# A change to a kernel

A Trainium2 kernel in Tile for eight cores. Each change is traced through the code before it is run; then its result is given, and at the end why.

## The inputs

From the reference program:

~~~python
D_MODEL = 1024
BATCH = 1
SEQ = 512
DEPTH = 1
MIX_WIDTH = D_MODEL
FOURIER_WIDTH = MIX_WIDTH // 2
N_FOURIER_GROUPS = 4
FOURIER_GROUP = FOURIER_WIDTH // N_FOURIER_GROUPS
N_DIFF_HEADS = 4
DIFF_V_DIM = (MIX_WIDTH - FOURIER_WIDTH) // N_DIFF_HEADS
DIFF_QK_DIM = DIFF_V_DIM // 2
Q_WIDTH = N_DIFF_HEADS * 2 * DIFF_QK_DIM
V_WIDTH = N_DIFF_HEADS * DIFF_V_DIM
IN_COLS = FOURIER_WIDTH + 2 * Q_WIDTH + V_WIDTH
Q_BLOCK = 128
N_BUCKETS = 32
MAX_DISTANCE = 128
N_EXPERTS = 32
TOP_K = 4
D_FF = D_MODEL
SWIGLU_ALPHA = 1.702
SWIGLU_LIMIT = 7.0
MOE_BLOCK = 128
EPS = 1e-6
kernel_name = "hybrid_fourier_diffattn_moe_block"
_drawn_inputs = setup_float32
def setup_float32(seed: int = 0) -> dict:
    key = jax.random.key(0)
    ks = jax.random.split(key, 24)
    f32 = jnp.float32
    L, D = DEPTH, D_MODEL
    nrm = lambda k, shape, s: jax.random.normal(k, shape, f32) * s
    return {
        "x": nrm(ks[0], (BATCH, SEQ, D), 1.0),
        "c": nrm(ks[1], (BATCH, D), 1.0),
        "w_ada": nrm(ks[2], (L, D, 6 * D), D ** -0.5),
        "b_ada": nrm(ks[3], (L, 6 * D), 0.1),
        "g_mix": 1.0 + nrm(ks[4], (L, D), 0.05),
        "w_in": nrm(ks[5], (L, D, IN_COLS), D ** -0.5),
        "w_fourier": nrm(ks[6], (L, N_FOURIER_GROUPS, FOURIER_GROUP, FOURIER_GROUP), FOURIER_GROUP ** -0.5),
        "q_norm_g": 1.0 + nrm(ks[7], (L, DIFF_QK_DIM), 0.05),
        "k_norm_g": 1.0 + nrm(ks[8], (L, DIFF_QK_DIM), 0.05),
        "lambda_q1": nrm(ks[9], (L, DIFF_QK_DIM), 0.1),
        "lambda_k1": nrm(ks[10], (L, DIFF_QK_DIM), 0.1),
        "lambda_q2": nrm(ks[11], (L, DIFF_QK_DIM), 0.1),
        "lambda_k2": nrm(ks[12], (L, DIFF_QK_DIM), 0.1),
        "g_subln": 1.0 + nrm(ks[13], (L, DIFF_V_DIM), 0.05),
        "w_out": nrm(ks[14], (L, MIX_WIDTH, D), MIX_WIDTH ** -0.5),
        "rel_bias": nrm(ks[15], (N_BUCKETS, N_DIFF_HEADS), 0.5),
        "g_ffn": 1.0 + nrm(ks[16], (L, D), 0.05),
        "w_router": nrm(ks[17], (L, D, N_EXPERTS), D ** -0.5),
        "b_router": nrm(ks[18], (L, N_EXPERTS), 0.01),
        "w1": nrm(ks[19], (L, N_EXPERTS, D, 2 * D_FF), D ** -0.5),
        "b1": nrm(ks[20], (L, N_EXPERTS, 2 * D_FF), 0.02),
        "w2": nrm(ks[21], (L, N_EXPERTS, D_FF, D), D_FF ** -0.5),
        "b2": nrm(ks[22], (L, N_EXPERTS, D), 0.02),
    }
def setup_float32(seed=0):
    import zlib
    import numpy as np
    out = dict(_drawn_inputs(seed))
    spreads = {}
    factors = {'q_norm_g': 4.398,
     'k_norm_g': 4.345,
     'lambda_q1': 24.9,
     'lambda_k1': 31.008,
     'lambda_k2': 33.04,
     'b_router': 3.31,
     'b1': 6.949,
     'b2': 8.0,
     'lambda_q2': 8.0}
    for name, (base, spread) in spreads.items():
        noise = np.random.default_rng([zlib.crc32(name.encode()), seed]).standard_normal(out[name].shape)
        drawn = base * np.exp(spread * noise) if base else spread * noise
        out[name] = __import__('jax').numpy.asarray(drawn.astype(out[name].dtype))
    for name, factor in factors.items():
        out[name] = (out[name] * factor).astype(out[name].dtype)
    return out
def setup_inputs():
    return {k: jnp.asarray(v).astype(jnp.bfloat16) for k, v in setup_float32(0).items()}
~~~

## The kernel

This version passes the check below. Parts that the changes do not touch are left out, as marked.

~~~python
import math
import ml_dtypes
import numpy as np
import concourse.bass as bass
from concourse import mybir
BF = mybir.dt.bfloat16
F32 = mybir.dt.float32
F32R = mybir.dt.float32r
I32 = mybir.dt.int32
ALU = mybir.AluOpType
ACTF = mybir.ActivationFunctionType
AX = mybir.AxisListType
# ... lines 13 to 15 left out
NBF = ml_dtypes.bfloat16
# ... lines 17 to 21 left out
def _bucket(rel):
    nb, max_exact = 16, 8
    n = np.abs(rel)
    nf = np.maximum(n, 1).astype(np.float32)
    lg = np.log(nf / np.float32(max_exact)).astype(np.float32)
    large = max_exact + (lg / np.float32(math.log(128 / max_exact)) * np.float32(nb - max_exact)).astype(np.int32)
    large = np.minimum(large, nb - 1)
    return np.where(rel > 0, nb, 0) + np.where(n < max_exact, n, large)
def _consts():
    i = np.arange(128)
    ident = np.eye(128)
    flip = ident[::-1]
    upper = (i[:, None] < i[None, :]).astype(np.float32)
    ones = np.ones((128, 128))
    iota = np.broadcast_to(i[None, :], (128, 128))
    th = 2 * np.pi * np.outer(i, i) / 128
    cc = np.cos(th) / math.sqrt(128)
    sc = -np.sin(th) / math.sqrt(128)
    fold = (i[:, None] % 64 == i[None, :] % 64)
    blk = (i[:, None] // 64 == i[None, :] // 64) / 64.0
    tab = np.stack([ident, flip, upper, ones, iota, cc, sc, fold, blk], 1).astype(NBF)
    t = np.arange(512)
    ts = 2 * np.pi * (np.outer(t, t) % 512) / 512
    dft = np.stack([np.cos(ts), np.sin(ts)], 1) / math.sqrt(512)
    rel = np.arange(1024) - 511
    b = _bucket(rel)
    oh = np.zeros((32, 1024), np.float32)
# ... lines 49 to 55 stand in the diff
    asg[:, 32:40] = np.arange(8) / 1024
    asg[:, 40:56] = e.reshape(8, 4)[:, 2:4].reshape(16)
    return tab, dft.astype(NBF), oh.astype(NBF), poh, sel, asg
def kernel(tc, ins, outs):
    nc = tc.nc
    V, A, P, T, SP = nc.vector, nc.scalar, nc.gpsimd, nc.tensor, nc.sync
    tab_np, dft_np, oh_np, poh_np, sel_np, asg_np = _consts()
    c_tab = nc.inline_tensor(tab_np, "c_tab")
    c_dft = nc.inline_tensor(dft_np, "c_dft")
# ... lines 65 to 70 left out
    x, c, w_ada = ins["x"], ins["c"], ins["w_ada"]
    pid = nc.partition_id()
    hd = pid // 2
    half = pid % 2
    ET = mybir.EngineType
    big = tc.alloc_tile_pool(name="big", bufs=1)
    cp = tc.alloc_tile_pool(name="cp", bufs=1)
    ps = tc.alloc_tile_pool(name="ps", bufs=8, space=bass.MemoryType.PSUM)
    def bank(shape, dt=F32, name="b"):
        return ps.tile(shape, dt, name=name, tag="b")
    IDB_t = cp.tile([128, 128], BF, name="idb")
    IDB = IDB_t[:]
    tab = cp.tile([128, 8, 128], BF, name="tab")
    FLIP, UPP, ONB, IOTA, CC, SC, FOLDB, BLKB = (tab[:, j, :] for j in range(8))
# ... lines 85 to 92 stand in the diff
    wrm = cp.tile([128, 128], BF, name="wrm")
    def warm(n):
        wp = bank([128, 128], name="wp")
        for i_ in range(4 * n):
            T.matmul(wp[:], wrm[:], wrm[:], start=True, stop=True)
    KB = 1024
    W1OFF = (0, 48 * KB, 96 * KB)
    W2OFF = (32 * KB, 80 * KB, 128 * KB)
    queue = []
    def at_off(shape, dt, name, kb):
        return big.tile(shape, dt, name=name, offset=kb * KB)
    def ld(out, in_):
        i = SP.dma_start(out=out, in_=in_)
        queue.append(i)
        if len(queue) > LIM:
            tc.add_manual_dep(i.ins, queue[-1 - LIM].ins.name, mybir.DependencyInfo(mybir.DependencyClass.Sync, mybir.DependencyReason.DATA), reason="bound the queue")
        return i
# ... lines 110 to 116 stand in the diff
    def load_w2(eidx, slot):
        w2t = big.tile([128, 8, 1024], BF, name="w2t", offset=W2OFF[slot])
        src2 = ins["w2"][0, bass.ds(eidx, 1)].rearrange("o (k p) f -> p (o k) f", p=128)
        for k in range(0, 8, 2):
# ... lines 121 to 129 stand in the diff
        A.preload_act_table_set("natural_log_exp_and_others")
        c_sb = fp.tile([128, 8], BF, name="c_sb")
        SP.dma_start(out=c_sb[:], in_=c.rearrange("o (p k) -> p (o k)", k=8))
        SP.dma_start(out=IDB, in_=c_tab[:, 0, :])
        wad1 = at_off([128, 8, 256], BF, "wad1", 136)
        wsrc = w_ada[0].rearrange("(p k) f -> p k f", k=8)
        for k in range(0, 8, 4):
            ld(wad1[:, k:k + 4, :], wsrc[:, k:k + 4, bass.ds(pid * 256, 256)])
        xs = at_off([128, 4, 1024], BF, "xs", 112)
        for t in range(4):
            base = (256 - half * 256 if t >= 2 else half * 256) + (t % 2) * 128
            ld(xs[:, t, :], x[0, bass.ds(base, 128), :])
        vrow = fp.tile([67, 128], BF, name="vrow")
        P.dma_start(out=vrow[0:48, :], in_=ins["b_ada"][0].rearrange("(k p) -> k p", p=128))
        P.dma_start(out=vrow[48:56, :], in_=ins["g_mix"][0].rearrange("(k p) -> k p", p=128))
        P.dma_start(out=vrow[56:64, :], in_=ins["g_ffn"][0].rearrange("(k p) -> k p", p=128))
        for j, nm in ((64, "q_norm_g"), (65, "k_norm_g")):
            P.dma_start(out=vrow[j:j + 1, :].rearrange("o (m e) -> o m e", m=2), in_=ins[nm][:, :].unsqueeze(1).broadcast_to([1, 2, 64]))
        P.dma_start(out=vrow[66:67, :], in_=ins["g_subln"][:, :])
        rb = fp.tile([32, 1], BF, name="rb")
        ohs = fp.tile([32, 1024], BF, name="ohs")
        wqb = at_off([128, 8, 4, 128], BF, "wqb", 120)
        wis = ins["w_in"][0].rearrange("(k p) (ty g e) -> p k ty g e", p=128, ty=4, g=4)
        for ty in (2, 1, 3, 0):
            if ty == 1:
                SP.dma_start(out=tab[:], in_=c_tab[:, 1:9, :])
                SP.dma_start(out=rb[:], in_=ins["rel_bias"][:, :])
                SP.dma_start(out=ohs[:], in_=c_oh[:])
            ld(wqb[:, :, ty, :], wis[:, :, ty, bass.ds(hd, 1), :].rearrange("p k o e -> p k (o e)"))
# ... lines 159 to 161 left out
        SP.dma_start(out=wf[:], in_=ins["w_fourier"][0, 0])
        lamv = fp.tile([128, 4, 64], BF, name="lamv")
        for j, nm in enumerate(("lambda_q1", "lambda_k1", "lambda_q2", "lambda_k2")):
            SP.dma_start(out=lamv[:, j, :], in_=ins[nm][:, :].broadcast_to([128, 64]))
        wad2 = fp.tile([128, 8, 512], BF, name="wad2")
        for k in range(0, 8, 2):
            ld(wad2[:, k:k + 2, :], wsrc[:, k:k + 2, bass.ds(2048 + pid * 512, 512)])
        bsl = fp.tile([4, 128], BF, name="bsl")
        SP.dma_start(out=bsl[:], in_=ins["b_ada"][0, bass.ds(2048 + pid * 512, 512)].rearrange("(k p) -> k p", p=128))
        dft = at_off([128, 4, 2, 256], BF, "dft", 140)
        for t in range(4):
            base = (256 - half * 256 if t >= 2 else half * 256) + (t % 2) * 128
            ld(dft[:, t], c_dft[bass.ds(base, 128), :, bass.ds(half * 256, 256)])
        wo = at_off([128, 8, 1024], BF, "wo", 48)
        wos = ins["w_out"][0].rearrange("(k p) d -> p k d", p=128)
        for k in range(8):
            ld(wo[:, k, :], wos[:, k, :])
        wrb = fp.tile([128, 8, 32], BF, name="wrb")
        SP.dma_start(out=wrb[:], in_=ins["w_router"][0].rearrange("(k p) e -> p k e", p=128))
        brb = fp.tile([1, 32], BF, name="brb")
        SP.dma_start(out=brb[:], in_=ins["b_router"][:, :])
        SP.dma_start(out=poh[:], in_=c_pid[bass.ds(pid, 1)].rearrange("o p k -> p (o k)"))
        xo = fp.tile([128, 512], BF, name="xo")
        for dh in range(2):
            for hf in range(2):
                SP.dma_start(out=xo[dh * 64 + hf * 32:dh * 64 + hf * 32 + 32, :], in_=x[0, bass.ds(pid * 32 + hf * 256, 32), dh * 512:(dh + 1) * 512])
        gfb = fp.tile([128, 512], BF, name="gfb")
        for dh in range(2):
# ... lines 190 to 197 stand in the diff
        V.memset(wrm[:], 0.0)
        warm(9)
        V.memset(epsc[:], EPS)
        e2t = fp.tile([2, 128], F32, name="e2t")
        V.memset(e2t[:], EPS)
        V.memset(e2t[0:1, :], 0.0)
        epsr = fp.tile([2, 128], F32R, name="epsr")
        V.tensor_copy(epsr[:], e2t[:])
        onf = fp.tile([1, 128], F32, name="onf")
# ... lines 207 to 212 left out
        A.activation(cf[:], c_sb[:], ACTF.Exp, scale=-1.0)
        V.tensor_scalar(cf[:], cf[:], 1.0, None, ALU.add)
        V.reciprocal(cf[:], cf[:])
        V.tensor_tensor(cf[:], cf[:], c_sb[:], ALU.mult)
        chl = fp.tile([128, 8, 2], BF, name="chl")
        V.tensor_copy(chl[:, :, 0], cf[:])
        V.tensor_tensor(chl[:, :, 1], cf[:], chl[:, :, 0], ALU.subtract)
        def mod_part(wt, nch, name):
            mp = bank([128, nch, 2], name=name)
            for j in range(nch):
                for k in range(8):
                    T.matmul(mp[:, j, :], wt[:, k, j * 128:(j + 1) * 128], chl[:, k, :], start=k == 0, stop=k == 7)
            mine = fp.tile([128, nch], F32, name=name + "m")
            V.tensor_reduce(mine[:], mp[:], AX.X, ALU.add)
# ... lines 227 to 229 left out
        with tc.collective(replica_groups=G8, shared_outs=[mall1[:]], sems=1) as cc:
            n = cc.remote_dma_broadcast_einops(mall1[:], m1[:], remote_sem=cc.sems[0], repeat="R p f -> S p R f")
            cc.wait_inc(cc.sems[0], n, acquire=[mall1[:]])
        ssq = fp.tile([128, 4], F32, name="ssq")
        junk = at_off([128, 2, 1024], BF, "junk", 128)
        V.scalar_tensor_tensor(junk[:, 1, :], xs[:, 0, :], 1.0, xs[:, 0, :], ALU.mult, ALU.mult, accum_out=ssq[:, 0:1])
        for t in range(1, 4):
            A.activation(junk[:, 0, :], xs[:, t, :], ACTF.Square, accum_out=ssq[:, t:t + 1])
        vps = bank([128, 67], BF, name="vps")
        T.transpose(vps[:], vrow[:], IDB[0:67, 0:67])
        xTp = [bank([128, 2, 512], BF, name="xp") for _ in range(4)]
        for t in range(4):
            for k in range(8):
                T.transpose(xTp[k // 2][:, k % 2, t * 128:(t + 1) * 128], xs[:, t, k * 128:(k + 1) * 128], IDB)
# ... lines 244 to 246 left out
        V.tensor_tensor(modT[:], mall1[:].rearrange("p r j -> p (r j)"), vecT[:, 0:16], ALU.add)
        acol = fp.tile([128, 8], F32, name="acol")
        V.scalar_tensor_tensor(acol[:], modT[:, 8:16], 1.0, vecT[:, 48:56], ALU.add, ALU.mult)
# ... lines 250 to 252 left out
        V.tensor_scalar(vecT[:, 64:65], vecT[:, 64:65], 0.125, None, ALU.mult)
        V.tensor_scalar(vecT[:, 66:67], vecT[:, 66:67], 0.8, None, ALU.mult)
        xa = at_off([128, 8, 512], F32R, "xa", 96)
        wq = at_off([128, 8, 4, 128], F32R, "wq", 80)
        warm(5)
        P.tensor_copy(wq[:, 0:4, 2, :], wqb[:, 0:4, 2, :])
        P.tensor_copy(wq[:, 4:8, 2, :], wqb[:, 4:8, 2, :])
        for k in range(8):
            if k in (1, 3, 5):
                A.activation(xa[:, k, :], xTp[k // 2][:, k % 2, :], ACTF.Copy, scale=acol[:, k:k + 1])
            else:
                V.tensor_scalar(xa[:, k, :], xTp[k // 2][:, k % 2, :], acol[:, k:k + 1], None, ALU.mult)
        A.copy(wq[:, :, 1, :], wqb[:, :, 1, :])
        P.tensor_copy(wq[:, :, 3, :], wqb[:, :, 3, :])
        P.tensor_copy(wq[:, :, 0, :], wqb[:, :, 0, :])
# ... lines 268 to 270 left out
        A.activation(lnv[:], ssq[:], ACTF.Ln, scale=1.0 / 1024, bias=epsc[:])
        A.activation(rinv[:], lnv[:], ACTF.Exp, scale=-0.5)
        A.activation(rv[:, :, 0], lnv[:], ACTF.Exp, scale=0.5)
        V.tensor_scalar(rv[:, :, 1], ssq[:], 1.0 / 1024, EPS, ALU.mult, ALU.add)
# ... lines 275 to 278 left out
        V.tensor_copy(idr[:], IDB)
# ... lines 280 to 304 left out
        P.dma_start(out=line_d[:].rearrange("(o n) -> o n", o=1), in_=lsb[:])
# ... lines 306 to 405 left out
        def four1():
            for tt in range(2):
# ... lines 408 to 411 left out
                for j in range(2):
# ... lines 413 to 415 left out
                    else:
                        A.activation(v12[:, t, :], fpz[:, j, :], ACTF.Copy, scale=rinv[:, t:t + 1])
        def four2():
            yfp = bank([128, 256], name="yfp")
# ... lines 420 to 422 left out
            A.copy(mixT[:, 0, :], yfp[:])
# ... lines 424 to 436 left out
        mrp = bank([4, 128], name="mrp")
        T.transpose(mrp[:], m2_[:], IDF)
        mrow = fp.tile([4, 128], F32, name="mrow")
        V.tensor_tensor(mrow[:], mrp[:], bsl[:], ALU.add)
        with tc.collective(replica_groups=G8, shared_outs=[mod_d[:]], sems=1) as cc:
            n = cc.remote_dma_broadcast_einops(mod_d[:], mrow[:], remote_sem=cc.sems[0], repeat="R p f -> S (R p) f")
            cc.wait_inc(cc.sems[0], n, acquire=[mod_d[:]])
        modB = at_off([128, 3, 512], F32, "modB", 122)
        msrc = mod_d[:].rearrange("(v h q) p -> h v (q p)", v=4, h=2)
        for dh in range(2):
            P.dma_start(out=modB[dh * 64:(dh + 1) * 64], in_=msrc[dh:dh + 1, 0:3, :].broadcast_to([64, 3, 512]))
        wrr = fp.tile([128, 8, 32], F32R, name="wrr")
        P.tensor_copy(wrr[:], wrb[:])
        brr = fp.tile([1, 32], F32R, name="brr")
        P.tensor_copy(brr[:], brb[:])
        a2b = at_off([128, 512], F32, "a2b", 132)
        P.tensor_scalar(modB[:, 2, :], modB[:, 2, :], 1.0, None, ALU.add)
        P.tensor_tensor(a2b[:], modB[:, 2, :], gfb[:], ALU.mult)
# ... lines 455 to 457 left out
        V.tensor_scalar(lamc[:], rs[:].rearrange("p (i m) -> p i m", m=2)[:, :, 1], lam[:], None, ALU.mult)
        V.tensor_scalar(rs[:], rs[:], linv[:], None, ALU.mult)
# ... lines 460 to 463 left out
        for i in range(2):
            V.tensor_scalar(ot[:, i, :], op[:, 2 * i + 1, :], lamc[:, i:i + 1], None, ALU.mult)
            V.scalar_tensor_tensor(osb[:, i, :], op[:, 2 * i, :], rs[:, 2 * i:2 * i + 1], ot[:, i, :], ALU.mult, ALU.subtract)
            A.activation(ot[:, i, :], osb[:, i, :], ACTF.Square, accum_out=oss[:, i:i + 1])
        A.activation(oss[:], oss[:], ACTF.Ln, scale=1.0 / 128, bias=epsl[:])
        A.activation(oss[:], oss[:], ACTF.Exp, scale=-0.5)
        otp = bank([128, 2, 128], BF, name="otp")
        for i in range(2):
            V.tensor_scalar(onb[:, i, :], osb[:, i, :], oss[:, i:i + 1], None, ALU.mult)
            T.transpose(otp[:, i, :], onb[:, i, :], IDB)
        V.tensor_scalar(mixT[:, 1, :], otp[:].rearrange("p a b -> p (a b)"), vecT[:, 66:67], None, ALU.mult)
        mx = fp.tile([128, 2, 8, 32], BF, name="mx")
        with tc.collective(replica_groups=G8, shared_outs=[mx[:]], sems=1) as cc:
            n = cc.remote_dma_broadcast_einops(mx[:], mixT[:], remote_sem=cc.sems[0], rearrange="R p c (S t) -> S p c R t")
            cc.wait_inc(cc.sems[0], n, acquire=[mx[:]])
        xm = bank([128, 512], name="xm")
        for ck in range(8):
            cs, h = ck // 4, ck % 4
            for dh in range(2):
                T.matmul(xm[dh * 64:(dh + 1) * 64, :], mx[:, cs, 2 * h:2 * h + 2, :].rearrange("p a b -> p (a b)"), wo[:, cs * 4 + h, dh * 512:(dh + 1) * 512], start=ck == 0, stop=ck == 7)
        warm(8)
        V.tensor_tensor(x2[:], xm[:], modB[:, 0, :], ALU.mult)
        V.tensor_tensor(x2[:], x2[:], xo[:], ALU.add)
        sqj = fp.tile([128, 512], BF, name="sqj")
        sq1 = fp.tile([128, 1], F32, name="sq1")
        A.activation(sqj[:], x2[:], ACTF.Square, accum_out=sq1[:])
        fo = bank([128, 1], name="fo")
        T.matmul(fo[:], FOLD, sq1[:], start=True, stop=True)
        warm(10)
        ri2 = fp.tile([128, 1], F32, name="ri2")
        A.activation(ri2[:], fo[:], ACTF.Ln, scale=1.0 / 1024, bias=epsc[:])
        A.activation(ri2[:], ri2[:], ACTF.Exp, scale=-0.5)
        h2f = at_off([128, 512], F32, "h2f", 130)
# ... lines 497 to 502 stand in the diff
        h2T = at_off([128, 4, 128], F32R, "h2T", 134)
        A.copy(h2T[:], hT[:])
        lgp = bank([64, 32], name="lgp")
        for k in range(8):
            T.matmul(lgp[:], h2T[:, k % 4, (k // 4) * 64:(k // 4) * 64 + 64], wrr[:, k, :], start=k == 0, stop=False)
        T.matmul(lgp[:], onr[0:1, 0:64], brr[:], start=False, stop=True)
        warm(16)
        lg = fp.tile([64, 32], F32, name="lg")
# ... lines 511 to 514 left out
        V.tensor_scalar(ntop[:], top[:, 0:1], -1.0, None, ALU.mult)
        ex = fp.tile([64, 32], F32, name="ex")
        A.activation(ex[:], lg[:], ACTF.Exp, bias=ntop[:])
        A.preload_act_table_set("sigmoid_and_others")
        exm = fp.tile([64, 32], F32, name="exm")
        gs = fp.tile([64, 1], F32, name="gs")
        V.scalar_tensor_tensor(exm[:], lg[:], top[:, 3:4], ex[:], ALU.is_ge, ALU.mult, accum_out=gs[:])
        V.reciprocal(gs[:], gs[:])
        V.tensor_scalar(gate[:], exm[:], gs[:], None, ALU.mult)
    mp = tc.alloc_tile_pool(name="mp", bufs=1, reuse_waits="tile")
    h2a = mp.tile([128, 4, 1024], BF, name="h2a")
    gal = mp.tile([128, 4, 32], F32, name="gal")
    with tc.collective(replica_groups=G8, shared_outs=[h2a[:], gal[:]], sems=2) as cc:
        n2 = 0
        for dh in range(2):
            n2 += cc.remote_dma_broadcast_einops(h2a[:, :, dh * 512:(dh + 1) * 512], h2b[dh * 64:(dh + 1) * 64, :], remote_sem=cc.sems[1], repeat="R (p j) f -> S (R p) j f", sizes={"j": 4})
        n1 = cc.remote_dma_broadcast_einops(gal[:], gate[:], remote_sem=cc.sems[0], repeat="R (p j) f -> S (R p) j f", sizes={"j": 4})
        cc.wait_inc(cc.sems[1], n2, acquire=[h2a[:]])
        cc.wait_inc(cc.sems[0], n1, acquire=[gal[:]])
    mk = mp.tile([128, 4, 32], BF, name="mk")
    mki = V.tensor_scalar(mk[:], gal[:], 0.0, None, ALU.is_gt)
    first = len(queue)
    w1s[1] = load_w1(pid * 4 + 1, 1)
    w2s[1] = load_w2(pid * 4 + 1, 1)
    tc.add_manual_dep(queue[first].ins, mki.ins.name, mybir.DependencyInfo(mybir.DependencyClass.Sync, mybir.DependencyReason.DATA), reason="leave the queues to the exchange")
    rk = bank([128, 4, 32], name="rk")
    T.matmul(rk[:], UPP, mk[:], start=True, stop=False)
    for d in range(1, 4):
        T.matmul(rk[:, d:4, :], ONB, mk[:, 0:4 - d, :], start=False, stop=d == 3)
# ... lines 544 to 583 stand in the diff
        t8 = mp.tile([128, 8], F32, name="ast8")
        t16 = mp.tile([128, 2, 16], F32, name="ast16")
        ro = mp.tile([128, 1], F32, name="asro")
# ... lines 587 to 778 stand in the diff
    t1 = big.tile([128, 512], F32, name="t1", offset=66 * KB)
    gtf = big.tile([128, 512], F32, name="gtf", offset=76 * KB)
    for dh in range(2):
        SP.dma_start(out=gtf[dh * 64:(dh + 1) * 64, :], in_=msrc[dh:dh + 1, 3, :].broadcast_to([64, 512]))
    fall = big.tile([128, 8, 512], BF, name="fall", offset=68 * KB)
    for dh in range(2):
# ... lines 785 to 791 stand in the diff
            else:
                V.tensor_tensor(outp[:, j, ds_], cpp[:], accb[:, j, ds_], ALU.add)
    with tc.collective(replica_groups=G8, shared_outs=[part[:]], sems=2) as cc:
        ns_ = []
        for dh in range(2):
            hs, ds_ = slice(dh * 64, dh * 64 + 64), slice(dh * 512, dh * 512 + 512)
            ns_.append(cc.remote_dma_broadcast_einops(part[hs], outp[:, :, ds_], remote_sem=cc.sems[dh], rearrange="R (S p) j f -> S (p j) R f"))
        for dh in range(2):
            cc.wait_inc(cc.sems[dh], ns_[dh], acquire=[part[dh * 64:(dh + 1) * 64]])
    ysp = [bank([128, 512], name="ysp") for _ in range(2)]
    for dh in range(2):
        hs = slice(dh * 64, dh * 64 + 64)
        for r in range(8):
            T.matmul(ysp[dh][hs, :], IDB[hs, hs], part[hs, r, :], start=r == 0, stop=r == 7)
        V.tensor_tensor(t1[hs, :], ysp[dh][hs, :], gtf[hs, :], ALU.mult)
        V.tensor_tensor(fin[hs, :], t1[hs, :], x2[hs, :], ALU.add)
    with tc.collective(replica_groups=G8, shared_outs=[fall[:]], sems=2) as cc:
        ns_ = []
        for dh in range(2):
            hs = slice(dh * 64, dh * 64 + 64)
            ns_.append(cc.remote_dma_broadcast_einops(fall[hs], fin[hs, :], remote_sem=cc.sems[dh], repeat="R p f -> S p R f"))
        for dh in range(2):
            cc.wait_inc(cc.sems[dh], ns_[dh], acquire=[fall[dh * 64:(dh + 1) * 64]])
    for dh in range(2):
        for hf in range(2):
            SP.dma_start(out=outs[0][0, hf * 256:(hf + 1) * 256, dh * 512:(dh + 1) * 512].rearrange("(r i) d -> i r d", r=8), in_=fall[dh * 64 + hf * 32:dh * 64 + hf * 32 + 32, :, :])
# ... lines 818 to 820 left out
    cp.release()
    big.release()
~~~

## The check

Each version is built for the chip and then run in the instruction-level simulator with its race detector on. The run must end, and the outputs must be finite and agree with the reference within bounds. A version can fail by a data race, a semaphore race, a deadlock, NaN or inf, wrong values, a read of memory that it has not written, or a refusal by the build. The simulator fills memory that was never written with NaN and refuses most reads of bytes that still belong to an earlier tile. Tile gives a tile its slot at its first write; tiles of one tag take their slots in the order in which the code first writes them, while other ready work may be reordered; a deadlock over slots is found when the kernel is built.

## Change 1, to the kernel above

~~~diff
--- before.py
+++ after.py
@@ -49,7 +49,7 @@
     oh[b, np.arange(1024)] = 1
     oh[:, 1023] = 0
     poh = np.broadcast_to(np.eye(8, dtype=np.float32)[:, None, :], (8, 128, 8)).copy()
-    sel = np.broadcast_to(np.eye(6)[:, :, None], (6, 6, 64)).astype(NBF)
+    sel = np.broadcast_to(np.eye(4)[:, :, None], (4, 4, 128)).astype(NBF)
     e = np.arange(32)
     asg = np.zeros((128, 56), np.float32)
     asg[:, 0:32] = e / 64
@@ -85,8 +85,9 @@
     x2 = cp.tile([128, 512], F32, name="x2")
     epsc = cp.tile([128, 1], F32, name="epsc")
     poh = cp.tile([128, 8], F32, name="poh")
-    bias = cp.tile([6, 4, 512], BF, name="bias")
-    sel = cp.tile([6, 6, 64], BF, name="sel")
+    b2t = cp.tile([4, 1024], BF, name="b2t")
+    b1T = cp.tile([128, 2, 256], F32, name="b1T")
+    sel = cp.tile([4, 4, 128], BF, name="sel")
     asg = cp.tile([128, 56], F32, name="asg")
     h2b = cp.tile([128, 512], BF, name="h2b")
     gate = cp.tile([64, 32], F32, name="gate")
@@ -110,7 +111,7 @@
     def load_w1(eidx, slot):
         w1t = big.tile([128, 8, 2048], BF, name="w1t", offset=W1OFF[slot])
         src1 = ins["w1"][0, bass.ds(eidx, 1)].rearrange("o (k p) f -> p (o k) f", p=128)
-        for n in (0, 2, 1, 3):
+        for n in range(4):
             for k in range(0, 8, 2):
                 ld(w1t[:, k:k + 2, n * 512:(n + 1) * 512], src1[:, k:k + 2, n * 512:(n + 1) * 512])
         return w1t
@@ -121,9 +122,6 @@
             for n in range(2):
                 ld(w2t[:, k:k + 2, n * 512:(n + 1) * 512], src2[:, k:k + 2, n * 512:(n + 1) * 512])
         return w2t
-    def load_bias(e, eidx, q):
-        q.dma_start(out=bias[0:4, e, :], in_=ins["b1"][0, bass.ds(eidx, 1), :].rearrange("o (n f) -> (o n) f", n=4))
-        q.dma_start(out=bias[4:6, e, :], in_=ins["b2"][0, bass.ds(eidx, 1), :].rearrange("o (n f) -> (o n) f", n=2))
     order = tc.manual_schedule()
     order.__enter__()
     with tc.tile_pool(name="fp", bufs=1) as fp:
@@ -190,8 +188,9 @@
             SP.dma_start(out=gfb[dh * 64:(dh + 1) * 64, :], in_=ins["g_ffn"][:, dh * 512:(dh + 1) * 512].broadcast_to([64, 512]))
         SP.dma_start(out=sel[:], in_=c_sel[:])
         SP.dma_start(out=asg[:], in_=c_asg[:])
-        for e in range(2):
-            load_bias(e, pid * 4 + e, SP)
+        SP.dma_start(out=b2t[0:2, :], in_=ins["b2"][0, bass.ds(pid * 4, 2), :])
+        b1r = at_off([128, 2, 256], BF, "b1r", 64)
+        SP.dma_start(out=b1r[:], in_=ins["b1"][0].rearrange("(r e) (c f) -> (e c) r f", r=2, c=8))
         w1s, w2s = {}, {}
         w1s[0] = load_w1(pid * 4, 0)
         w2s[0] = load_w2(pid * 4, 0)
@@ -497,6 +496,12 @@
         V.scalar_tensor_tensor(h2f[:], x2[:], ri2[:], a2b[:], ALU.mult, ALU.mult)
         V.tensor_tensor(h2b[:], h2f[:], modB[:, 1, :], ALU.add)
         V.tensor_tensor(h2f[:], h2f[:], modB[:, 1, :], ALU.add)
+        btp = bank([128, 2, 256], BF, name="btp")
+        for par in range(2):
+            for r in range(2):
+                T.transpose(btp[:, par, r * 128:(r + 1) * 128], b1r[:, r, :].rearrange("p (f two) -> p f two", two=2)[:, :, par], IDB)
+        A.copy(b1T[:, 0], btp[:, 0])
+        A.activation(b1T[:, 1], btp[:, 1], ACTF.Copy, bias=1.0)
         hT = bank([128, 4, 128], name="hT")
         for q_ in range(4):
             T.transpose(hT[:, q_, :], h2f[:, q_ * 128:(q_ + 1) * 128], IDF)
@@ -544,40 +549,124 @@
     cn = bank([128, 32], name="cn")
     for j in range(4):
         T.matmul(cn[:], ONB, mk[:, j, :], start=j == 0, stop=j == 3)
+    CE = [ET.PE, ET.Activation, ET.DVE, ET.Pool]
     rke = mp.tile([128, 4, 32], F32, name="rke")
+    rown = mp.tile([128, 4, 4], F32, name="rown")
+    ghl = mp.tile([128, 4, 4, 2], BF, name="ghl")
+    sts, ys, Ss, hgs, gcs = {}, {}, {}, {}, {}
+    def slots(e):
+        return 128 if e < 3 else 64
+    def sel_build(rc, S, dbl=False):
+        if dbl:
+            V.tensor_tensor(S[:].rearrange("p j (a b) -> p (j a) b", a=2).rearrange("p (j a) b -> p j a b", a=2), IOTA[:, 0:64].unsqueeze(1).unsqueeze(1).broadcast_to([128, 4, 2, 64]), rc.unsqueeze(3).broadcast_to([128, 4, 2, 64]), ALU.is_equal)
+        else:
+            V.tensor_tensor(S[:], IOTA.unsqueeze(1).broadcast_to([128, 4, 128]), rc.broadcast_to([128, 4, 128]), ALU.is_equal)
+    def newS():
+        return mp.tile([128, 4, 128], BF, name="S", tag="S", bufs=2)
+    def newhg():
+        return mp.tile([128, 8, 128], BF, name="hg", tag="hg", bufs=2)
+    def begin(e):
+        Ss[e] = newS()
+        sel_build(rown[:, :, e:e + 1], Ss[e], e == 3) if e < 3 else sel_build(rown[:, :, e:e + 1].broadcast_to([128, 4, 2]), Ss[e], True)
+        hgs[e] = newhg()
+        sts[e] = mp.tile([128, 4, 128], BF, name="st%d" % e)
+        ys[e] = mp.tile([128, 1024 if e < 3 else 512], BF, name="y%d" % e)
+        gcs[e] = mp.tile([128, 1], F32, name="gc%d" % e)
+    def gather(S, hg, ns):
+        for n in range(2):
+            gp_ = bank([128, 4, ns], name="gp_")
+            for k in range(4):
+                kk = n * 4 + k
+                for j in range(4):
+                    T.matmul(gp_[:, k, :], h2a[:, j, kk * 128:(kk + 1) * 128], S[:, j, 0:ns], start=j == 0, stop=j == 3)
+            (A.copy if n else V.tensor_copy)(hg[:, n * 4:(n + 1) * 4, 0:ns], gp_[:])
+    def scatter(e, S, st, gc):
+        stp = bank([128, 4, 128], BF, name="stp")
+        for j in range(4):
+            T.transpose(stp[:, j, :], S[:, j, :], IDB)
+        A.copy(st[:], stp[:])
+        gq = bank([128, 2], name="gq")
+        for j in range(4):
+            T.matmul(gq[:], S[:, j, :], ghl[:, j, e, :], start=j == 0, stop=j == 3)
+        V.tensor_reduce(gc[:], gq[:], AX.X, ALU.add)
+    def g1(e, hg, act, s, ns):
+        w1t = w1s[e]
+        nch = 256 // ns
+        zp = bank([128, nch, 2, ns], name="zp")
+        for c_ in range(nch):
+            cc_ = s * nch + c_
+            for par in range(2):
+                for k in range(8):
+                    wv = w1t[:, k, cc_ * 256:(cc_ + 1) * 256].rearrange("p (f two) -> p f two", two=2)
+                    T.matmul(zp[:, c_, par, :], wv[:, :, par], hg[:, k, 0:ns], start=k == 0, stop=k == 7)
+        g = mp.tile([128, nch, ns], F32, name="g", tag="g", bufs=2)
+        l = mp.tile([128, nch, ns], BF, name="l", tag="l", bufs=1)
+        sg = mp.tile([128, nch, ns], BF, name="sg", tag="sg", bufs=2)
+        for c_ in range(nch):
+            cc_ = s * nch + c_
+            V.tensor_scalar(g[:, c_, :], zp[:, c_, 0, :], b1o[:, e, 0, cc_:cc_ + 1], 7.0, ALU.add, ALU.min)
+        A.activation(sg[:], g[:], ACTF.Sigmoid, scale=1.702)
+        for c_ in range(nch):
+            cc_ = s * nch + c_
+            V.tensor_scalar(l[:, c_, :], zp[:, c_, 1, :], b1o[:, e, 1, cc_:cc_ + 1], 8.0, ALU.add, ALU.min)
+        V.scalar_tensor_tensor(l[:], l[:], -6.0, g[:], ALU.max, ALU.mult)
+        V.tensor_tensor(act[:, s * nch:(s + 1) * nch, 0:ns], l[:], sg[:], ALU.mult)
+    def g2(e, act, y, gc):
+        w2t = w2s[e]
+        yp = [bank([128, 512], name="yp") for dh in range(2)]
+        for c_ in range(8):
+            for dh in range(2):
+                T.matmul(yp[dh][:], act[:, c_, :], w2t[:, c_, dh * 512:(dh + 1) * 512], start=c_ == 0, stop=False)
+        for dh in range(2):
+            T.matmul(yp[dh][:], sel[:, e, :], b2t[:, dh * 512:(dh + 1) * 512], start=False, stop=True)
+        V.tensor_scalar(y[:, 0:512], yp[0][:], gc[:], None, ALU.mult)
+        A.activation(y[:, 512:1024], yp[1][:], ACTF.Copy, scale=gc[:])
+    def newact():
+        return mp.tile([128, 8, 128], BF, name="act", tag="act", bufs=2)
+    def acc_blocks(blocks, js=range(4)):
+        for j in js:
+            cps = [bank([128, 512], name="cp%d" % dh) for dh in range(2)]
+            for i_, (st, y) in enumerate(blocks):
+                for dh in range(2):
+                    T.matmul(cps[dh][:], st[:, j, :], y[:, dh * 512:(dh + 1) * 512], start=i_ == 0, stop=i_ == len(blocks) - 1 and dh == 0)
+            lo, hi = accb[:, j, 0:512], accb[:, j, 512:1024]
+            T.matmul(cps[1][:], IDB, hi, start=False, stop=True)
+            V.tensor_tensor(lo, cps[0][:], lo, ALU.add)
+            A.copy(hi, cps[1][:])
     V.scalar_tensor_tensor(rke[:], mk[:], 8192.0, rk[:], ALU.mult, ALU.add)
-    V.tensor_scalar(rke[:], rke[:], -8192.0, None, ALU.add)
+    V.tensor_scalar(rown[:, :, 0:2], rke[:, :, bass.ds(pid * 4, 2)], -8192.0, None, ALU.add)
+    begin(0)
+    gather(Ss[0], hgs[0], 128)
     cns = mp.tile([128, 32], F32, name="cns")
     V.tensor_copy(cns[:], cn[:])
     cni = mp.tile([128, 32], I32, name="cni")
     V.tensor_copy(cni[:], cn[:])
-    rown = mp.tile([128, 4, 4], F32, name="rown")
-    gown = mp.tile([128, 4, 4], F32, name="gown")
-    CE = [ET.PE, ET.Activation, ET.DVE, ET.Pool]
+    b1o = mp.tile([128, 4, 2, 8], F32, name="b1o")
     own = mp.tile([128, 4], I32, name="own")
-    V.tensor_copy(rown[:, :, 0:2], rke[:, :, bass.ds(pid * 4, 2)])
-    V.tensor_copy(gown[:, :, 0:2], gal[:, :, bass.ds(pid * 4, 2)])
+    for e in range(2):
+        V.tensor_copy(b1o[:, e], b1T[:, :, bass.ds(pid * 32 + e * 8, 8)])
+    V.tensor_copy(ghl[:, :, 0:2, 0], gal[:, :, bass.ds(pid * 4, 2)])
+    V.tensor_tensor(ghl[:, :, 0:2, 1], gal[:, :, bass.ds(pid * 4, 2)], ghl[:, :, 0:2, 0], ALU.subtract)
     V.tensor_copy(own[:, 0:2], cni[:, bass.ds(pid * 4, 2)])
     nreg = {}
-    for e in range(2):
-        nreg[e] = nc.values_load(own[0:1, e:e + 1], engines=CE, min_val=0, max_val=512)
     cown = mp.tile([128, 2], F32, name="cown")
     V.tensor_copy(cown[:], cns[:, bass.ds(pid * 4, 2)])
     er, late, anyreg = {}, {}, []
     def assign():
         w = mp.tile([128, 8, 4], F32, name="asw")
-        V.scalar_tensor_tensor(w[:].rearrange("p c e -> p (c e)"), cns[:], 64.0, asg[:, 0:32], ALU.max, ALU.add)
+        P.tensor_scalar(w[:].rearrange("p c e -> p (c e)"), cns[:], 64.0, None, ALU.max)
+        P.tensor_tensor(w[:].rearrange("p c e -> p (c e)"), w[:].rearrange("p c e -> p (c e)"), asg[:, 0:32], ALU.add)
         wd = mp.tile([128, 8, 2], F32, name="aswd")
-        V.tensor_copy(wd[:], w[:, :, 2:4])
+        P.tensor_copy(wd[:], w[:, :, 2:4])
         wdf = wd[:].rearrange("p c h -> p (c h)")
         cnd = mp.tile([128, 8, 2], F32, name="ascn")
-        V.tensor_copy(cnd[:], cns[:].rearrange("p (c e) -> p c e", e=4)[:, :, 2:4])
+        P.tensor_copy(cnd[:], cns[:].rearrange("p (c e) -> p c e", e=4)[:, :, 2:4])
         cmp_ = mp.tile([128, 16, 16], BF, name="ascmp")
         rD = mp.tile([128, 16], F32, name="asrd")
-        V.tensor_tensor(cmp_[:], wdf.unsqueeze(1).broadcast_to([128, 16, 16]), wdf.unsqueeze(2).broadcast_to([128, 16, 16]), ALU.is_gt)
-        V.tensor_reduce(rD[:], cmp_[:], AX.X, ALU.add)
+        ENG.tensor_tensor(cmp_[:], wdf.unsqueeze(1).broadcast_to([128, 16, 16]), wdf.unsqueeze(2).broadcast_to([128, 16, 16]), ALU.is_gt)
+        ENG.tensor_reduce(rD[:], cmp_[:], AX.X, ALU.add)
         ld = mp.tile([128, 8], F32, name="asld")
-        V.tensor_tensor(ld[:], w[:, :, 0], w[:, :, 1], ALU.add)
+        ENG.tensor_tensor(ld[:], w[:, :, 0], w[:, :, 1], ALU.add)
         m = mp.tile([128, 8, 16], F32, name="asm")
         mo = mp.tile([128, 16], F32, name="asmo")
         rC = mp.tile([128, 8], F32, name="asrc")
@@ -587,192 +676,114 @@
         res = mp.tile([128, 2, 2], F32, name="asres")
         resi = mp.tile([128, 2, 2], I32, name="asresi")
         for r in range(2):
-            V.tensor_tensor(ld[:], ld[:], asg[:, 32:40], ALU.add)
+            ENG.tensor_tensor(ld[:], ld[:], asg[:, 32:40], ALU.add)
             c2 = cmp_[:, 0:4, :].rearrange("p a b -> p (a b)").rearrange("p (a b) -> p a b", b=8)
-            V.tensor_tensor(c2, ld[:].unsqueeze(1).broadcast_to([128, 8, 8]), ld[:].unsqueeze(2).broadcast_to([128, 8, 8]), ALU.is_lt)
-            V.tensor_reduce(rC[:], c2, AX.X, ALU.add)
+            ENG.tensor_tensor(c2, ld[:].unsqueeze(1).broadcast_to([128, 8, 8]), ld[:].unsqueeze(2).broadcast_to([128, 8, 8]), ALU.is_lt)
+            ENG.tensor_reduce(rC[:], c2, AX.X, ALU.add)
             if r:
-                V.tensor_scalar(rC[:], rC[:], 8.0, None, ALU.add)
-            V.tensor_tensor(t8[:], rC[:], poh[:], ALU.mult)
-            V.tensor_reduce(ro[:], t8[:], AX.X, ALU.add)
-            V.tensor_scalar(mo[:], rD[:], ro[:], None, ALU.is_equal)
-            V.tensor_tensor(t16[:, 0], mo[:], asg[:, 40:56], ALU.mult)
-            V.tensor_tensor(t16[:, 1], mo[:], cnd[:].rearrange("p c h -> p (c h)"), ALU.mult)
-            V.tensor_reduce(res[:, r], t16[:], AX.X, ALU.add)
+                ENG.tensor_scalar(rC[:], rC[:], 8.0, None, ALU.add)
+            ENG.tensor_tensor(t8[:], rC[:], poh[:], ALU.mult)
+            ENG.tensor_reduce(ro[:], t8[:], AX.X, ALU.add)
+            ENG.tensor_scalar(mo[:], rD[:], ro[:], None, ALU.is_equal)
+            ENG.tensor_tensor(t16[:, 0], mo[:], asg[:, 40:56], ALU.mult)
+            ENG.tensor_tensor(t16[:, 1], mo[:], cnd[:].rearrange("p c h -> p (c h)"), ALU.mult)
+            ENG.tensor_reduce(res[:, r], t16[:], AX.X, ALU.add)
             if r == 0:
-                V.tensor_tensor(m[:], rD[:].unsqueeze(1).broadcast_to([128, 8, 16]), rC[:].unsqueeze(2).broadcast_to([128, 8, 16]), ALU.is_equal)
-                V.tensor_tensor(m[:], m[:], wdf.unsqueeze(1).broadcast_to([128, 8, 16]), ALU.mult)
-                V.tensor_reduce(t8[:], m[:], AX.X, ALU.add)
-                V.tensor_tensor(ld[:], ld[:], t8[:], ALU.add)
-        V.tensor_copy(resi[:], res[:])
-        V.tensor_scalar(t8[:, 0:1], res[:, 1, 1:2], 64.0, None, ALU.add)
-        V.tensor_tensor(t8[:, 0:1], t8[:, 0:1], res[:, 0, 1:2], ALU.max)
-        V.tensor_tensor(t8[:, 0:1], t8[:, 0:1], cown[:, 1:2], ALU.max)
-        anyi = mp.tile([128, 1], I32, name="anyi")
-        V.tensor_copy(anyi[:], t8[:, 0:1])
+                ENG.tensor_tensor(m[:], rD[:].unsqueeze(1).broadcast_to([128, 8, 16]), rC[:].unsqueeze(2).broadcast_to([128, 8, 16]), ALU.is_equal)
+                ENG.tensor_tensor(m[:], m[:], wdf.unsqueeze(1).broadcast_to([128, 8, 16]), ALU.mult)
+                ENG.tensor_reduce(t8[:], m[:], AX.X, ALU.add)
+                ENG.tensor_tensor(ld[:], ld[:], t8[:], ALU.add)
+            yield
+        ENG.tensor_copy(resi[:], res[:])
+        ENG.tensor_scalar(t8[:, 0:1], res[:, 1, 1:2], 64.0, None, ALU.add)
+        ENG.tensor_tensor(t8[:, 1:2], t8[:, 0:1], res[:, 0, 1:2], ALU.max)
+        ENG.tensor_tensor(t8[:, 0:1], t8[:, 1:2], cown[:, 1:2], ALU.max)
+        anyi = mp.tile([128, 2], I32, name="anyi")
+        ENG.tensor_copy(anyi[:], t8[:, 0:2])
         late["anyi"], late["resi"] = anyi, resi
         for r in range(2):
             er[2 + r] = nc.values_load(resi[0:1, r, 0:1], engines=[ET.SP, ET.DVE], min_val=0, max_val=31)
-            V.tensor_copy(rown[:, :, 2 + r:3 + r], rke[:, :, bass.ds(er[2 + r], 1)])
-            V.tensor_copy(gown[:, :, 2 + r:3 + r], gal[:, :, bass.ds(er[2 + r], 1)])
         for r in (2, 3):
-            load_bias(r, er[r], SP)
+            SP.dma_start(out=b2t[r:r + 1, :], in_=ins["b2"][0, bass.ds(er[r], 1), :])
         w1s[2] = load_w1(er[2], 2)
         w2s[2] = load_w2(er[2], 2)
+        yield
+        V.tensor_scalar(rke[:], rke[:], -8192.0, None, ALU.add)
+        for r in (2, 3):
+            V.tensor_copy(rown[:, :, r:r + 1], rke[:, :, bass.ds(er[r], 1)])
+            V.tensor_copy(b1o[:, r], b1T[:, :, bass.ds(er[r] * 8, 8)])
+            V.tensor_copy(ghl[:, :, r:r + 1, 0], gal[:, :, bass.ds(er[r], 1)])
+            V.tensor_tensor(ghl[:, :, r:r + 1, 1], gal[:, :, bass.ds(er[r], 1)], ghl[:, :, r:r + 1, 0], ALU.subtract)
     def load_rest():
         w1s[3] = load_w1(er[3], 0)
         w2s[3] = load_w2(er[3], 0)
+    ENG = V
     accb = mp.tile([128, 4, 1024], BF, name="accb")
-    P.memset(accb[:], 0.0)
-    sts, ys, Ss, hgs = {}, {}, {}, {}
-    def sel_build(e, ns, base, S):
-        rc = rown[:, :, e:e + 1]
-        if base:
-            rb_ = mp.tile([128, 4, 1], F32, name="rb_", tag="rb_", bufs=2)
-            V.tensor_scalar(rb_[:], rc, -float(base), None, ALU.add)
-            rc = rb_[:]
-        V.tensor_tensor(S[:], IOTA[:, 0:ns].unsqueeze(1).broadcast_to([128, 4, ns]), rc.broadcast_to([128, 4, ns]), ALU.is_equal)
-    def gate_build(e, S64, Sd):
-        P.tensor_tensor(Sd[:], S64.unsqueeze(2).broadcast_to([128, 4, 2, 64]), gown[:, :, e:e + 1].unsqueeze(3).broadcast_to([128, 4, 2, 64]), ALU.mult)
-    def scatter(Sd, st):
-        stp = bank([128, 4, 128], BF, name="stp")
-        for j in range(4):
-            T.transpose(stp[:, j, :], Sd[:, j].rearrange("p a b -> p (a b)"), IDB)
-        A.copy(st[:], stp[:])
-    def gather(S, hg, ns):
-        for n in range(2):
-            gp_ = bank([128, 4, ns], name="gp_")
-            for k in range(4):
-                kk = n * 4 + k
-                for j in range(4):
-                    T.matmul(gp_[:, k, :], h2a[:, j, kk * 128:(kk + 1) * 128], S[:, j, :], start=j == 0, stop=j == 3)
-            (A.copy if n else V.tensor_copy)(hg[:, n * 4:(n + 1) * 4, :], gp_[:])
-    def g1(e, hg64, act, n):
-        w1t = w1s[e]
-        zp = bank([128, 512], name="zp")
-        for k in range(8):
-            for h in range(2):
-                T.matmul(zp[h * 64:(h + 1) * 64, :], hg64[:, k, :], w1t[:, k, (2 * h + n) * 512:(2 * h + n + 1) * 512], start=k == 0, stop=False)
-        for h in range(2):
-            T.matmul(zp[h * 64:(h + 1) * 64, :], sel[:, 2 * h + n, :], bias[:, e, :], start=False, stop=True)
-        zv = zp[:].rearrange("p (f two) -> p f two", two=2)
-        g = mp.tile([128, 256], F32, name="g", tag="g", bufs=2)
-        V.tensor_scalar(g[:], zv[:, :, 0], 7.0, None, ALU.min)
-        sg = mp.tile([128, 256], BF, name="sg", tag="sg", bufs=2)
-        A.activation(sg[:], g[:], ACTF.Sigmoid, scale=1.702)
-        l = mp.tile([128, 256], BF, name="l", tag="l", bufs=1)
-        V.tensor_scalar(l[:], zv[:, :, 1], 7.0, -7.0, ALU.min, ALU.max)
-        V.scalar_tensor_tensor(l[:], l[:], 1.0, g[:], ALU.add, ALU.mult)
-        V.tensor_tensor(act[:, n * 256:(n + 1) * 256], l[:], sg[:], ALU.mult)
-    def tr(act, at):
-        atp = bank([128, 4, 128], BF, name="atp")
-        for c_ in range(4):
-            T.transpose(atp[:, c_, :], act[:, c_ * 128:(c_ + 1) * 128], IDB)
-        A.copy(at[:], atp[:])
-    def g2(e, at, y):
-        w2t = w2s[e]
-        yp = bank([128, 512], name="yp")
-        for i_ in range(8):
-            c_, h = i_ // 2, i_ % 2
-            for dh in range(2):
-                T.matmul(yp[dh * 64:(dh + 1) * 64, :], at[:, c_, h * 64:(h + 1) * 64], w2t[:, h * 4 + c_, dh * 512:(dh + 1) * 512], start=i_ == 0, stop=False)
-        for dh in range(2):
-            T.matmul(yp[dh * 64:(dh + 1) * 64, :], sel[:, 4 + dh, :], bias[:, e, :], start=False, stop=True)
-        A.copy(y[:], yp[:])
-    def newact():
-        return mp.tile([128, 512], BF, name="act", tag="act", bufs=2)
-    def newat():
-        return mp.tile([128, 4, 128], BF, name="at", tag="at", bufs=2)
-    def newSd():
-        return mp.tile([128, 4, 2, 64], BF, name="Sd", tag="Sd", bufs=2)
-    def acc_blocks(blocks, js=range(4)):
-        for j in js:
-            cps = [bank([128, 512], name="cp%d" % dh) for dh in range(2)]
-            for i_, (st, y) in enumerate(blocks):
-                for dh in range(2):
-                    T.matmul(cps[dh][:], st[dh * 64:(dh + 1) * 64, j, :], y[dh * 64:(dh + 1) * 64, :], start=i_ == 0, stop=i_ == len(blocks) - 1 and dh == 0)
-            lo, hi = accb[:, j, 0:512], accb[:, j, 512:1024]
-            T.matmul(cps[1][:], IDB, hi, start=False, stop=True)
-            V.tensor_tensor(lo, cps[0][:], lo, ALU.add)
-            A.copy(hi, cps[1][:])
-    stx = [mp.tile([128, 4, 128], BF, name="stx%d" % b) for b in range(2)]
-    yx = [mp.tile([128, 512], BF, name="yx%d" % b) for b in range(2)]
-    def pair(e, hg, acts, ats, yy, mid, mid2):
-        g1(e, hg[:, :, 0:64], acts[0], 0)
-        g1(e, hg[:, :, 0:64], acts[0], 1)
-        g1(e, hg[:, :, 64:128], acts[1], 0)
-        tr(acts[0], ats[0])
-        g1(e, hg[:, :, 64:128], acts[1], 1)
-        g2(e, ats[0], yy[0])
-        mid()
-        tr(acts[1], ats[1])
-        mid2()
-        g2(e, ats[1], yy[1])
+    stx = mp.tile([128, 4, 128], BF, name="stx")
+    yx = mp.tile([128, 1024], BF, name="yx")
+    gcx = mp.tile([128, 1], F32, name="gcx")
     def extra(e, base, tiles=None):
         with tc.If(nreg[e] > base):
             if tiles is None:
-                Sx = mp.tile([128, 4, 128], BF, name="Sx", tag="S", bufs=2)
-                hgx = mp.tile([128, 8, 128], BF, name="hgx", tag="hg", bufs=2)
-                tiles = [newact(), newact()], [newat(), newat()], [newSd(), newSd()], Sx, hgx
-            acts, ats, Sds, Sx, hgx = tiles
-            sel_build(e, 128, base, Sx)
+                tiles = newS(), newhg(), newact(), mp.tile([128, 4, 1], F32, name="rb_", tag="rb_", bufs=1)
+            Sx, hgx, act, rb_ = tiles
+            V.tensor_scalar(rb_[:], rown[:, :, e:e + 1], -float(base), None, ALU.add)
+            sel_build(rb_[:], Sx)
             gather(Sx, hgx, 128)
-            for b in range(2):
-                gate_build(e, Sx[:, :, b * 64:(b + 1) * 64], Sds[b])
-            def mid2():
-                for b in range(2):
-                    scatter(Sds[b], stx[b])
-            pair(e, hgx, acts, ats, yx, lambda: None, mid2)
-            acc_blocks([(stx[b], yx[b]) for b in range(2)])
+            for s in range(4):
+                g1(e, hgx, act, s, 128)
+            scatter(e, Sx, stx, gcx)
+            g2(e, act, yx, gcx)
+            acc_blocks([(stx, yx)])
             if base + 128 < 512:
                 extra(e, base + 128, tiles)
-    def begin(e):
-        nb = 2 if e < 3 else 1
-        Ss[e] = mp.tile([128, 4, 64 * nb], BF, name="S", tag="S", bufs=2)
-        sel_build(e, 64 * nb, 0, Ss[e])
-        hgs[e] = mp.tile([128, 8, 64 * nb], BF, name="hg", tag="hg", bufs=2)
-        for b in range(nb):
-            sds[e, b] = newSd()
-            gate_build(e, Ss[e][:, :, b * 64:(b + 1) * 64], sds[e, b])
-            sts[e, b] = mp.tile([128, 4, 128], BF, name="st%d%d" % (e, b), tag="st%d%d" % (e, b))
-            ys[e, b] = mp.tile([128, 512], BF, name="y%d%d" % (e, b), tag="y%d%d" % (e, b))
-    def front(e):
-        gather(Ss[e], hgs[e], 64 * (2 if e < 3 else 1))
-    def front2(e):
-        for b in range(2 if e < 3 else 1):
-            scatter(sds[e, b], sts[e, b])
-    sds = {}
-    begin(0)
-    front(0)
-    front2(0)
-    for e in range(4):
-        if e < 3:
-            begin(e + 1)
-            def mid():
-                front(e + 1)
-                if e == 0:
-                    assign()
-            pair(e, hgs[e], [newact(), newact()], [newat(), newat()], [ys[e, 0], ys[e, 1]], mid, lambda: front2(e + 1))
-        else:
-            blocks = [(sts[i_, b], ys[i_, b]) for i_ in range(3) for b in range(2)]
-            a0, at0 = newact(), newat()
-            g1(e, hgs[e], a0, 0)
-            g1(e, hgs[e], a0, 1)
-            acc_blocks(blocks, range(3))
-            tr(a0, at0)
-            acc_blocks(blocks, range(3, 4))
-            g2(e, at0, ys[e, 0])
+    asn = assign()
+    for e in range(2):
+        nreg[e] = nc.values_load(own[0:1, e:e + 1], engines=CE, min_val=0, max_val=512)
+    for e in range(3):
+        act = newact()
+        g1(e, hgs[e], act, 0, 128)
         if e == 0:
+            next(asn)
+        g1(e, hgs[e], act, 1, 128)
+        if e == 0:
+            next(asn)
+        g1(e, hgs[e], act, 2, 128)
+        if e == 0:
+            next(asn)
+        begin(e + 1)
+        g1(e, hgs[e], act, 3, 128)
+        gather(Ss[e + 1], hgs[e + 1], slots(e + 1))
+        scatter(e, Ss[e], sts[e], gcs[e])
+        g2(e, act, ys[e], gcs[e])
+        if e == 0:
+            next(asn, None)
+            P.memset(accb[:], 0.0)
             extra(0, 128)
             load_rest()
         if e == 2:
             anyreg.append(nc.values_load(late["anyi"][0:1, 0:1], engines=CE, min_val=0, max_val=1024))
+            anyreg.append(nc.values_load(late["anyi"][0:1, 1:2], engines=CE, min_val=0, max_val=1024))
+    blocks = [(sts[i_], ys[i_]) for i_ in range(3)]
+    act = newact()
+    g1(3, hgs[3], act, 0, 64)
+    scatter(3, Ss[3], sts[3], gcs[3])
+    g1(3, hgs[3], act, 1, 64)
+    acc_blocks(blocks)
+    yp = bank([128, 512], name="yp")
+    for c_ in range(8):
+        for dh in range(2):
+            T.matmul(yp[dh * 64:(dh + 1) * 64, :], act[:, c_, 0:64], w2s[3][:, c_, dh * 512:(dh + 1) * 512], start=c_ == 0, stop=False)
+    for dh in range(2):
+        T.matmul(yp[dh * 64:(dh + 1) * 64, :], sel[:, 3, 0:64], b2t[:, dh * 512:(dh + 1) * 512], start=False, stop=True)
+    A.activation(ys[3][:], yp[:], ACTF.Copy, scale=gcs[3][:])
     with tc.If(anyreg[0] > 128):
-        for r in range(2):
-            nreg[2 + r] = nc.values_load(late["resi"][0:1, r, 1:2], engines=CE, min_val=0, max_val=512)
         extra(1, 128)
-        extra(2, 128)
-        extra(3, 64)
+        with tc.If(anyreg[1] > 128):
+            for r in range(2):
+                nreg[2 + r] = nc.values_load(late["resi"][0:1, r, 1:2], engines=CE, min_val=0, max_val=512)
+            extra(2, 128)
+            extra(3, 64)
     outp = big.tile([128, 4, 1024], BF, name="outp", offset=48 * KB)
     part = big.tile([128, 8, 512], BF, name="part", offset=56 * KB)
     fin = big.tile([128, 512], BF, name="fin", offset=64 * KB)
@@ -785,7 +796,7 @@
         hs, ds_ = slice(dh * 64, dh * 64 + 64), slice(dh * 512, dh * 512 + 512)
         for j in range(4):
             cpp = bank([128, 512], name="cpp")
-            T.matmul(cpp[:], sts[3, 0][hs, j, :], ys[3, 0][hs, :], start=True, stop=j % 2 == 0)
+            T.matmul(cpp[:], sts[3][hs, j, :], ys[3][hs, :], start=True, stop=j % 2 == 0)
             if j % 2:
                 T.matmul(cpp[:], IDB, accb[:, j, ds_], start=False, stop=True)
                 A.copy(outp[:, j, ds_], cpp[:])
~~~

### Trace

1. Hunks in order.
 - `sel` constant becomes eye(4) widened to (4,4,128).
 - `bias` is replaced in `cp` by `b2t` [4,1024], `b1T` [128,2,256] F32 and a `sel` of [4,4,128].
 - `load_w1` visits n as 0,1,2,3; `load_bias` goes.
 - `b2t[0:2]` and `b1r` (offset 64 KiB, 1 KiB) are loaded on SP.
 - Four transposes into `btp` and two ScalarE copies fill `b1T`.
 - The expert section is rewritten: weights become stationary, gates are applied through `gc`, tags `S`, `hg`, `act`, `g`, `l`, `sg`, `rb_` hold the work, and `assign` becomes a generator.
 - The tail reads `sts[3]`, `ys[3]`.

2. Is the layout of `b1T` right? `"(r e) (c f) -> (e c) r f", r=2, c=8` gives e=16, f=256, so partition is e*8+c and the expert is r*16+e. The transpose puts expert column r*128+e*8+c = expert*8+c on the free axis and feature f/2 on the partition. `b1T[:, :, bass.ds(pid * 32 + e * 8, 8)]` is expert pid*4+e, chunks 0 to 7. For expert 31 the slice ends at 256, the tile's end. The output of each transpose is 128 unit-step bf16, an even run on a 4-byte boundary, the form in which the Trainium skill (PSUM) says each element lands at its own address. `btp` is 1 KiB per partition, inside one bank.

3. Who owns `b1r`'s bytes? It covers 64–65 KiB. `wo` covers 48–64 KiB, `wq` starts at 80, and expert slot 0 ends at 48. `load_w1(pid * 4 + 1, 1)` covers 48–80 but is issued after the `btp` transposes, so Tile makes it wait for them. Lines 306–405 are left out, and no printed tile takes 64 KiB between the load and its read.

4. Is `b2t` whole when `g2(0)` reads it? The matmul `T.matmul(yp[dh][:], sel[:, e, :], b2t[...])` contracts over all four partitions, so it would read rows 2 and 3 even if they were unwritten. The generator yields after r=0, after r=1, then after `load_w2(er[2], 2)`. The third `next(asn)` follows g1 with s=2 and therefore issues `b2t[r:r + 1, :]` for r=2,3 before `g2(0)`. Tile orders the matmul after those DMAs. The suspicion of an unwritten read ends at that third `next`.

5. Generator names. `ENG = V` is bound before the first `next`. The local `ld` is a tile inside `assign`, but `load_w1` uses the enclosing function `ld`. `er[2]`, `er[3]` live on SP and DVE; the b2, w1 and w2 loads use SP, and the copies of `rown`, `b1o`, `ghl` use V. The fourth `next(asn, None)` subtracts 8192 from `rke` and fills columns 2 and 3 before `begin(2)` in trip e=1. `begin(1)` in trip 0 reads column 1, already shifted by `rown[:, :, 0:2]`. So 8192 is subtracted exactly once per column.

6. `g1` by hand. With ns=128, nch=2 and zp is 2*2*128=512 floats, one bank; s=0..3 covers chunks 0..7. With ns=64, nch=4 gives 4*2*64=512, and s=0,1 covers 0..7. Each (chunk, parity) group runs k=0..7 before the next start; a later start clears written bits but leaves finished data, as the Trainium skill's PSUM page says. Columns cc*256+2p+par are gate and linear of feature cc*128+p, which matches `w2t[:, c_]` rows k*128+p.

7. Arithmetic. Linear: min(z+b+1, 8), then max -6, equals clamp(z+b, -7, 7)+1; the 1 comes from `bias=1.0` on parity 1. Gate: min(z+b, 7). The sigmoid takes 1.702*g. The product is unchanged from before.

8. Gates. `gq` sums S[token, slot] times the two bf16 parts of the gate, and the reduce adds the parts. An empty slot gives 0, so y there is 0. `st` is now 0/1, and y carries the gate. `scatter(e)` precedes `g2(e)`, so `gcs[e]` is written first.

9. Expert 3. `sel_build(..., True)` writes 4*2*64 columns, the same 64 slots twice. `gather` and `g1` use 0:64, all written. The transposed `st` and `gc` have 128 partitions of duplicates, so partition half dh of yp, scaled by `gcs[3]`, is output half dh, and the tail's `sts[3][hs]` with `ys[3][hs]` agrees. The operands have three free dims at most.

10. Does tag `S` with two bufs deadlock? S0 and S1 are first written at the two `begin` calls. `scatter(0)` frees S0. Sx in `extra(0)` takes that slot. In trip 1 `begin(2)` writes S2 while S1 is still owed to `scatter(1)`, which stands after `gather(Ss[2])` on TensorE. S2 needs the slot of S0/Sx, whose last reader, `scatter` in the If, is earlier. Slots come from the free pool at first write, so that slot is available. A strict rotation would instead hand S2 the slot of S1 and close a cycle, but nothing printed imposes one. In trip 2 S3 takes the slot freed by `scatter(1)`. The later extras come after `scatter(3)`.

11. Tags `hg` and `act`. `hgs[e+1]` is first written in `gather`, after the last g1 of e, so either slot serves. An `act` is consumed in `g2` before the next trip. `l` has one buffer, consumed by the V multiply before the next write. `rb_` is rewritten only in nested extras after its reader.

12. PSUM. Live at once at the start are rk, cn and a gp_; in a trip zp, gp_, stp, gq and two yp, each with later readers. Eight slots suffice.

13. Overflow and accumulation. `anyi[:, 0]` is the maximum over own expert 1, first late expert, and last late count+64; `anyi[:, 1]` drops own expert 1. `extra(3, 64)` therefore runs inside both conditions. `P.memset(accb)` stands before `extra(0)` and before `acc_blocks(blocks)`. `cps[1]` gets its stop on the identity matmul, `cps[0]` on the last block.

14. Space. `cp` trades 4096 bytes of `bias` for 2048+2048 and `sel` grows from 768 to 1024 bytes: +256. `mp` loses the `at`, `Sd` and three `st` tiles, more than it gains.

15. Engine legality. The Pool operations in `assign` touch only SBUF. The `scale=gc[:]` reads are [128,1] F32 per-partition scalars. GpSimd never reads `btp` or `zp`.

16. Weighing. No fault stands on the printed lines. The riskiest new access is `g2(0)` reading all four rows of `b2t`, closed by the third `next(asn)` that issues rows 2 and 3; second is S2's slot, closed by allocation from the free pool. Remaining doubt lies in the unseen use of 64 KiB and 256 bytes of `cp`. The forecast is a pass.

Verdict before the run: it passes the check (chance of passing: 77 in 100).

### Result

The version passed the check.

## Why change 1 passed

A near version deadlocked:

~~~text
concourse.bass_interp.DeadlockException: Deadlock detected!
Tile junk_313 (needed by I-315, InstActivation from kernel.py::236) is waiting for a slot of tag 'offset=131072 bytes=4096 bufs=1 align_bytes=32' of pool 'big' (bufs=1); live tiles on the bytes of that tag's free slots: b1r_201.
If tiles on the same bytes must be live at the same time, give one of them other bytes, for example with offset= or a larger ring window.
Core 0, ins I-316, InstActivation from kernel.py::236 deadlocked waiting for instruction I-315, InstActivation from kernel.py::236 to complete in instruction I-316
[cut]
~~~

From that version to this one:

~~~diff
--- before.py
+++ after.py
@@ -190,5 +190,5 @@
         SP.dma_start(out=asg[:], in_=c_asg[:])
         SP.dma_start(out=b2t[0:2, :], in_=ins["b2"][0, bass.ds(pid * 4, 2), :])
-        b1r = at_off([128, 2, 256], BF, "b1r", 128)
+        b1r = at_off([128, 2, 256], BF, "b1r", 64)
         SP.dma_start(out=b1r[:], in_=ins["b1"][0].rearrange("(r e) (c f) -> (e c) r f", r=2, c=8))
         w1s, w2s = {}, {}
~~~

The change loads the expert biases early and reads them late. `b1r` is written by an SP DMA in the load section, and its last readers are the `btp` transposes, which stand after `h2b` is computed. Between those points many `at_off` tiles come and go, so any other first write on the bytes given to `b1r` in that span waits for those transposes, and must not be one that they wait for in turn. This is where the version could most easily have broken.

`b1r = at_off([128, 2, 256], BF, "b1r", 64)` keeps it right. The tile is 2*256*2 = 1024 bytes, 64 to 65 KiB. Among printed tiles, `wo` ends at 64 KiB, `wq` begins at 80, and slot 0 ends at 48. The next user, `load_w1(pid * 4 + 1, 1)` at 48 to 80, is issued after the transposes.

The near version put it at 128. There `junk`, at offset 131072 with 4096 bytes, is written by a `V.scalar_tensor_tensor`, which the code lists first, and by the `ACTF.Square` activations on ScalarE; the message names an activation, I-315, as the instruction that needs the slot. The message names `b1r_201` as live on those bytes. `b1r` could be released only after its transposes. They read only `b1r` and `IDB`, but they stand in the code behind matmuls such as `fo`, which likely depend on `ssq`, and so on the instructions that write `junk`, through the `rinv` and `mixT` chain; the message names only the slot, its live tile and the waiting activations. The rule comes from the message: tiles on the same bytes cannot be live together.

On a chip. No chip run of this version is shown, and a pass in the simulator leaves that open.

The trace in hindsight. The forecast was right. Step 3 decided it: it placed `b1r` at 64–65 KiB, between `wo` and `wq`, and put the slot 1 load after the transposes. Step 12 is false in "Live at once at the start are rk, cn and a gp_": `gather` allocates two `gp_` banks, and `rk` has its last printed reader, the `rke` operation, before them. Step 1's "weights become stationary" holds only for `w1t` in `g1`: in `g2` the stationary operand is still `act`, and `w2t` is the moving one. Step 3 rested on lines 306–405, left out, and step 10 on allocation from the free pool. The pass settles the doubts about 64 KiB, the 256 bytes of `cp` and the `S` slots at build.

To carry over. When a change adds an early-loaded, late-read tile at a fixed offset, list every tile first written on those bytes between its load and its last reader, and check whether that reader depends on any of them or stands behind work that does.
